# A change to a kernel

A Trainium2 kernel in Tile for eight cores. Each change is traced through the code before it is run; then its result is given, and at the end why.

## The inputs

From the reference program:

~~~python
D_MODEL = 1024
BATCH = 1
SEQ = 1024
DEPTH = 1
HD = 64
QBLK = 128
A_GROUPS = 3
A_HEADS = 8
A_PATTERNS = ((128, 1), (512, 4), (2048, 16))
A_QKV_W = A_GROUPS * A_HEADS * HD
BRANCH_W = A_HEADS * HD
B_HEADS = 8
B_KV = 2
NSA_CMP_BLK = 32
NSA_CMP_STRIDE = 16
NSA_CMP_HIDDEN = 256
NSA_SEL_BLK = 64
NSA_N_SEL = 16
NSA_WINDOW = 512
C_HEADS = 8
C_KV = 2
C_WINDOW = 128
N_BRANCH = 3
DEEPNORM_ALPHA = (2 * DEPTH) ** 0.25
DEEPNORM_BETA = (8 * DEPTH) ** -0.25
LN_EPS = 1e-5
NEG = -1e30
FORCE_SCORE = 1e4
ATTN_SCALE = HD ** -0.5
IN_WIDTHS = (A_QKV_W, A_QKV_W, A_QKV_W, BRANCH_W,
             B_HEADS * HD, B_KV * HD, B_KV * HD, B_KV * HD, B_KV * HD, B_KV * HD, B_KV * HD,
             BRANCH_W, B_HEADS * 3,
             C_HEADS * HD, C_KV * HD, C_KV * HD, BRANCH_W,
             N_BRANCH * D_MODEL)
IN_COLS = sum(IN_WIDTHS)
kernel_name = "hybrid_dilated_nsa_swa_gated_deepnorm"
_drawn_inputs = setup_float32
def setup_float32(seed: int = 0) -> dict:
    key = jax.random.key(0)
    ks = jax.random.split(key, 11)
    x = jax.random.normal(ks[0], (BATCH, SEQ, D_MODEL), jnp.float32)
    w_in = jax.random.normal(ks[1], (DEPTH, D_MODEL, IN_COLS), jnp.float32) * D_MODEL ** -0.5
    b_in = 0.02 * jax.random.normal(ks[2], (DEPTH, IN_COLS), jnp.float32)
    w_cmp1 = jax.random.normal(ks[3], (DEPTH, 2, NSA_CMP_BLK * HD, NSA_CMP_HIDDEN), jnp.float32) * (NSA_CMP_BLK * HD) ** -0.5
    w_cmp2 = jax.random.normal(ks[4], (DEPTH, 2, NSA_CMP_HIDDEN, HD), jnp.float32) * NSA_CMP_HIDDEN ** -0.5
    cmp_pos = 0.02 * jax.random.normal(ks[5], (DEPTH, 2, NSA_CMP_BLK, HD), jnp.float32)
    sinks = 0.5 * jax.random.normal(ks[6], (DEPTH, C_HEADS), jnp.float32)
    w_branch = jax.random.normal(ks[7], (DEPTH, N_BRANCH, BRANCH_W, D_MODEL), jnp.float32) * (BRANCH_W ** -0.5 * DEEPNORM_BETA)
    w_out = jax.random.normal(ks[8], (DEPTH, D_MODEL, D_MODEL), jnp.float32) * (D_MODEL ** -0.5 * DEEPNORM_BETA)
    ln_g = 1.0 + 0.02 * jax.random.normal(ks[9], (DEPTH, D_MODEL), jnp.float32)
    ln_b = 0.02 * jax.random.normal(ks[10], (DEPTH, D_MODEL), jnp.float32)
    return {"x": x, "w_in": w_in, "b_in": b_in, "w_cmp1": w_cmp1, "w_cmp2": w_cmp2,
            "cmp_pos": cmp_pos, "sinks": sinks, "w_branch": w_branch, "w_out": w_out,
            "ln_g": ln_g, "ln_b": ln_b}
def setup_float32(seed=0):
    import zlib
    import numpy as np
    out = dict(_drawn_inputs(seed))
    spreads = {}
    factors = {'b_in': 8.0, 'cmp_pos': 64.0, 'sinks': 23.617, 'ln_g': 8.107, 'ln_b': 8.315}
    for name, (base, spread) in spreads.items():
        noise = np.random.default_rng([zlib.crc32(name.encode()), seed]).standard_normal(out[name].shape)
        drawn = base * np.exp(spread * noise) if base else spread * noise
        out[name] = __import__('jax').numpy.asarray(drawn.astype(out[name].dtype))
    for name, factor in factors.items():
        out[name] = (out[name] * factor).astype(out[name].dtype)
    return out
def setup_inputs():
    return {k: jnp.asarray(v).astype(jnp.bfloat16) for k, v in setup_float32(0).items()}
~~~

## The kernel

This version passes the check below. Parts that the changes do not touch are left out, as marked.

~~~python
import math
import ml_dtypes
import numpy as np
import concourse.bass as bass
from concourse import mybir
from concourse.replica_groups import logical_to_physical_core_id
from concourse.libnrt import CoreAddress, get_dma_mask_from_physical
from concourse.kernels.custom_comms.mesh import tile_mesh_allgather_device, tile_mesh_alltoall_device
BF = mybir.dt.bfloat16
F32 = mybir.dt.float32
ACTF = mybir.ActivationFunctionType
ALU = mybir.AluOpType
AX = mybir.AxisListType
PSUM = bass.MemoryType.PSUM
GROUPS = [list(range(8))]
BIG = 1e30
ALPHA = 2.0 ** 0.25
def input_shard_spec():
    return {}
def _bf(a):
    return np.asarray(a, np.float32).astype(ml_dtypes.bfloat16)
def _pieces(v):
    v = np.asarray(v, np.float64)
    out = []
    for _ in range(3):
        p = _bf(v).astype(np.float64)
        out.append(p)
        v = v - p
    return out
# ... lines 30 to 61 left out
        def akeys(g, diag):
            k = np.zeros((64, 1024))
            k[0] = -1.0
            k[1 + 3 * g:4 + 3 * g] = 1.0
            for i, p in enumerate(_pieces(sa[g] * t)):
                k[10 + i] = p
            if g == 2:
                k[13] = -BIG * (1 - par)
                k[14] = -BIG * par
            if diag:
                k[15 + 16 * g:31 + 16 * g] = late(fold[g])
            return k
        def bkeys(pos, diag=False):
            k = np.zeros((64, len(pos)))
            k[0] = -1.0
            k[1:4] = 1.0
            for i, p in enumerate(_pieces(sb * pos)):
                k[4 + i] = p
            if diag:
                k[7:23] = late(t)
            return k
# ... lines 83 to 118 left out
def kernel(tc, ins, outs):
    nc = tc.nc
    C = {k: nc.inline_tensor(v, name=f"cst_{k}") for k, v in _constants().items()}
# ... lines 122 to 124 left out
    mm = nc.tensor.matmul
    PE, DVE = mybir.EngineType.PE, mybir.EngineType.DVE
    with tc.tile_pool(name="sb", bufs=1) as sb, tc.tile_pool(name="ps", bufs=2, space=PSUM) as ps:
        def T(shape, dt, name, tag=None, bufs=None):
            return sb.tile(shape, dt, name=name, tag=tag or name, bufs=bufs)
        def pmm(name, shape=(128, 512), dt=F32):
            return ps.tile(list(shape), dt, name=name, tag="mm", bufs=2)
        def ps2(name):
            return ps.tile([128, 1024], F32, name=name, tag="s2", bufs=2)
        def pacc(name):
            return ps.tile([128, 512], F32, name=name, tag="acc", bufs=2)
        def ptile(name, dt=BF):
            return T([128, 1024], dt, name, tag="P", bufs=12)
        def vt(out, a, b, op):
            nc.vector.tensor_tensor(out, a, b, op)
# ... lines 140 to 144 left out
        ident = T([128, 128], BF, "ident")
# ... lines 146 to 156 left out
        def shared_col(c):
            return qa * (c[1] - c[0]) + qb_ * (c[2] - c[0]) + qc * (c[3] - c[1] - c[2] + c[0]) + kv64 + c[0]
        sh = [shared_col((5888, 5632, 7576, 6016)), shared_col((6144, 5760, 7448, 6272))]
        def ldw(dst, col, width=64):
            nc.sync.dma_start(out=dst, in_=wr[:, :, bass.ds(col, width)])
# ... lines 162 to 202 left out
        NCOL = [3072, 4608, 6400, 7704]
# ... lines 204 to 209 left out
        D = T([128, 1024], F32, "D", tag="t4a")
# ... lines 211 to 219 left out
        def amask(ap, width, base, cm, step, fill=-BIG):
            nc.gpsimd.affine_select(out=ap, in_=ap, pattern=[[step, width]], compare_op=ALU.is_ge, fill=fill,
                                    base=base, channel_multiplier=cm)
# ... lines 223 to 247 left out
        def tmul(pair, hf):
            hs = slice(hf * 512, hf * 512 + 512)
            pp = pmm(f"pp{pair}{hf}")
            for k in range(8):
                mm(pp[:], lhsT=Wt[:, k, pair, :], rhs=xT[:, k, hs], start=k == 0, stop=k == 7)
            return pp
# ... lines 254 to 261 left out
        pb2 = ps.tile([128, 1024], BF, name="pb2", tag="acc", bufs=2)
# ... lines 263 to 269 left out
        def tproj(pair, o, hf, extra=None, before=None):
            hs = slice(hf * 512, hf * 512 + 512)
            pp = before or tmul(pair, hf)
            if extra is not None:
                extra(pp, hs)
            nc.scalar.activation(o[:, hs], pp[:], ACTF.Identity, bias=biasS[:, pair:pair + 1], scale=sl[:, 5 + pair:6 + pair])
        def gather(dst, src, stream=None):
            tile_mesh_allgather_device(tc, dst, src, "R p f -> S p R f", replica_groups=GROUPS, stream=stream)
        CB = [ptile("CB0"), ptile("CB1")]
        def cbs(pp, hs):
            for u in range(2):
                vt(CB[u][:, hs].rearrange("p (j s) -> p j s", s=16), pp[:].rearrange("p (j s) -> p j s", s=16),
                   posb[:, 16 * u:16 * u + 16].unsqueeze(1).to_broadcast([128, 32, 16]), ALU.add)
        KVs = ptile("KVs")
        for hf in range(2):
# ... lines 285 to 291 left out
        def amax(pt, width, table, s, i):
            nc.vector.tensor_tensor_reduce(out=junk[:, 0:width], in0=pt, in1=table, scale=1.0, scalar=-3.0e38,
                                           op0=ALU.add, op1=ALU.max, accum_out=mst[:, s, i:i + 1])
        def g1(ap, r, lo, n):
            return ap[:, 4 * lo + r:4 * (lo + n - 1) + r + 1:4]
        def g2(ap, c):
            return ap[:, c:1024:8]
        Qa = T([128, 1024], BF, "Qa")
        Ka = T([128, 1024], BF, "Ka")
        for hf in range(2):
            tproj(0, Qa, hf)
        for hf in range(2):
            tproj(1, Ka, hf)
        def maxA(b):
            s0, s1 = pacc(f"a0s{b}"), ps2(f"a1s{b}")
            lo = max(b - 1, 0)
            wd = (b + 1 - lo) * 128
            mm(s0[:, 0:wd], lhsT=Qa[0:64, b * 128:b * 128 + 128], rhs=Ka[0:64, lo * 128:lo * 128 + wd], start=True, stop=True)
            r, ib = b // 2, b % 2
            wd1 = 128 * (ib + 1)
            mm(s1[:, 0:wd1], lhsT=g1(Qa[64:128, :], r, 128 * ib, 128), rhs=g1(Ka[64:128, :], r, 0, wd1), start=True, stop=True)
            amax(s0[:, 0:wd], wd, tA0[:, 256 - wd:256], IA0, b)
            amax(s1[:, 0:wd1], wd1, tA1[:, 256 - wd1:256], IA1, b)
# ... lines 315 to 317 left out
        def bqdup(pp, hs):
            nc.vector.tensor_scalar(bq0[:, hs], pp[64:128, :], biasT[64:128, 3:4], 0.125, ALU.add, ALU.mult)
        for hf in range(2):
            maxA(2 * hf)
            maxA(2 * hf + 1)
            tproj(2, Qb, hf)
        for hf in range(2):
# ... lines 325 to 327 left out
        def maxA2(b):
            s0 = pacc(f"a2s{b}")
            mm(s0[:, 0:128], lhsT=g2(Qb[0:64, :], b), rhs=g2(Kb[0:64, :], b), start=True, stop=True)
            amax(s0[:, 0:128], 128, tA2[:], IA2, b)
        hx = T([128, 2, 2, 64], F32, "hx")
        ph = [pmm("phk"), pmm("phv")]
        for m in range(2):
            for p in range(32):
                for k in range(2):
                    src = CB[p // 16][64 * k:64 * k + 64, p:p + 16 * 62 + 1:16]
                    mm(ph[k][:, 64 * m:64 * m + 63], lhsT=w1[p // 16][64 * k:64 * k + 64, p % 16, m * 128:m * 128 + 128],
                       rhs=src, start=p == 0, stop=p == 31)
                if p % 8 == 7:
                    maxA2(4 * m + p // 8)
        for k in range(2):
            nc.scalar.copy(hx[:, k, :, 0:63], ph[k][:, 0:128].rearrange("p (m j) -> p m j", m=2)[:, :, 0:63])
        hv = hx[:].rearrange("p k m j -> p (k m) j")[:, :, 0:63]
        hu = T([128, 4, 63], F32, "hu")
        vt(hu[:], hv, hv, ALU.mult)
        nc.vector.tensor_scalar(hu[:], hu[:], 0.044715, 1.0, ALU.mult, ALU.add)
        vt(hu[:], hu[:], hv, ALU.mult)
        nc.scalar.activation(hu[:], hu[:], ACTF.Tanh, scale=math.sqrt(2.0 / math.pi))
        hg = T([128, 4, 63], BF, "hg")
        nc.vector.scalar_tensor_tensor(hg[:], hu[:], 1.0, hv, ALU.add, ALU.mult)
        VT = ptile("VT")
        for hf in range(2):
            tproj(4, VT, hf)
        pk = pacc("pk")
        for m in range(2):
            mm(pk[0:64, 0:63], lhsT=w2[:, 0, m, :], rhs=hg[:, m, :], start=m == 0, stop=m == 1)
        CM = T([64, 130], BF, "CM")
        nc.gpsimd.memset(CM[:], 1.0)
        nc.vector.tensor_scalar(CM[:, 0:63], pk[0:64, 0:63], 0.5, None, ALU.mult)
        pk2 = pacc("pk2")
        for m in range(2):
            mm(pk2[0:63, 0:64], lhsT=hg[:, 2 + m, :], rhs=w2[:, 1, m, :], start=m == 0, stop=m == 1)
        nc.vector.tensor_scalar(CM[0:63, 64:128], pk2[0:63, 0:64], 0.5, None, ALU.mult)
        CMr = T([64, 8, 130], BF, "CMr")
        gather(CMr[:], CM[:])
        Kc = T([128, 1024], BF, "Kc")
        CV = T([128, 1024], BF, "CV")
        VS = ptile("VS")
        KA = T([128, 5184], BF, "KA")
# ... lines 371 to 380 left out
        KC = T([64, 130], BF, "KC")
        VC = KC[:, 64:129]
        nc.sync.dma_start(out=KC[:], in_=CMr[:, bass.ds(kv * 4 + 1, 1), :].rearrange("p o f -> p (o f)"))
        wm = T([128, 3, 8, 128], BF, "wm", tag="M6")
        for br in range(3):
            ldw(wm[:, br], pid * 128 + (8216 + 1024 * br), 128)
        wb = []
        for br in range(3):
            t = T([128, 4, 1024], BF, f"wb{br}", tag="w8", bufs=3)
            nc.sync.dma_start(out=t[:], in_=ins["w_branch"][0, br].rearrange("(t p) c -> p t c", p=128))
            wb.append(t)
        wo = T([128, 8, 1024], BF, "wo", tag="K16")
        nc.sync.dma_start(out=wo[:], in_=ins["w_out"][0].rearrange("(t p) c -> p t c", p=128))
# ... lines 394 to 405 left out
        NV = T([128, 8, 4, 65], BF, "NV")
        nc.gpsimd.memset(NV[:, :, :, 64:65], 1.0)
        G = T([128, 8, 195], BF, "G")
        MGs = [late[:, 1536 * h_:1536 * h_ + 1536].rearrange("p (s b t) -> p s b t", s=8, b=3) for h_ in range(2)]
        def filler():
            for b in range(8):
                pn = pmm(f"pn{b}")
                for k in range(8):
                    mm(pn[:, 0:259], lhsT=xT[:, k, b * 128:b * 128 + 128], rhs=Wn[:, k, :], start=k == 0, stop=k == 7)
                vt(NV[:, b, 0, 0:64], pn[:, 0:64], biasN[:, 0:64], ALU.add)
                vt(G[:, b, :], pn[:, 64:259], biasN[:, 64:259], ALU.add)
                yield
            for hf in range(2):
                for br in range(3):
                    pg = pmm(f"pg{br}{hf}")
                    for k in range(8):
                        mm(pg[:], lhsT=wm[:, br, k, :], rhs=xT[:, k, hf * 512:hf * 512 + 512], start=k == 0, stop=k == 7)
                    nc.scalar.activation(MGs[hf][:, :, br, :], pg[:].rearrange("p (s t) -> p s t", s=8),
                                         ACTF.Tanh, bias=biasM[:, br:br + 1], scale=0.5)
                    yield
        filler_it = filler()
        def fill(n=1):
            for _ in range(n):
                next(filler_it, None)
        mf = T([128, 16], BF, "mf")
        nc.vector.tensor_copy(mf[:], mst[:, IA1:IA2 + 1, :].rearrange("p s i -> p (s i)"))
        pj = pacc("pj")
        for b4 in range(4):
            mm(pj[:, 8 * b4:8 * b4 + 8], lhsT=selm[:, b4, :], rhs=mf[:, 0:8], start=True, stop=True)
        for b in range(8):
            mm(pj[:, 32 + 8 * b:40 + 8 * b], lhsT=selm[:, 4 + b, :], rhs=mf[:, 8:16], start=True, stop=True)
        mj = T([128, 96], F32, "mj")
        vt(mj[:, 0:32].rearrange("p (b r i) -> p b r i", b=4, r=4),
# ... lines 439 to 443 left out
        nc.vector.tensor_reduce(mk[:, 0, :].rearrange("p (i b) -> p i b", i=2),
                                mj[:, 0:32].rearrange("p (b r i) -> p i b r", b=4, r=4), axis=AX.X, op=ALU.add)
        nc.vector.tensor_reduce(mk[:, 1, :], mj[:, 32:96].rearrange("p (b c) -> p b c", b=8), axis=AX.X, op=ALU.add)
        vt(mk[:, 0, :], mk[:, 0, :], mk[:, 1, :], ALU.max)
        vt(mA[:, :, 0], mk[:, 0, :], mst[:, IA0, :], ALU.max)
        fill(2)
        V12 = T([128, 16, 65], BF, "V12")
        nc.gpsimd.memset(V12[:, :, 64:65], 1.0)
        pv = pmm("pv", (128, 16, 64), BF)
        for i in range(8):
            nc.tensor.transpose(pv[:, i], g1(VT[0:64, :], i // 2, 128 * (i % 2), 128), ident[0:64, 0:64])
        nc.scalar.copy(V12[:, 0:8, 0:64], pv[:, 0:8])
        pv2 = pmm("pv2", (128, 16, 64), BF)
        for i in range(8):
            nc.tensor.transpose(pv2[:, i], g2(VT[64:128, :], i), ident[64:128, 64:128])
        nc.scalar.copy(V12[:, 8:16, 0:64], pv2[:, 0:8])
        QA = T([128, 1024], BF, "QA")
        pq = pmm("pqa", (128, 1024), BF)
        for b in range(8):
            nc.tensor.transpose(pq[0:64, b * 128:b * 128 + 128], mA[:, b, :], ident[:])
            nc.tensor.transpose(pq[64:128, b * 128:b * 128 + 128], mA[:, b, :], ident[:])
        nc.scalar.copy(QA[:, 0:512], pq[:, 0:512])
        nc.vector.tensor_copy(QA[:, 512:1024], pq[:, 512:1024])
        def maxC(b):
            s1 = pacc(f"cs{b}")
            lo = max(b - 1, 0)
            wd = (b + 1 - lo) * 128
            mm(s1[:, 0:wd], lhsT=Qb[64:128, b * 128:b * 128 + 128], rhs=CV[64:128, lo * 128:lo * 128 + wd], start=True, stop=True)
            amax(s1[:, 0:wd], wd, tC[:, 256 - wd:256], IC, b)
        def pmask(ap, pattern, base, cm):
            nc.gpsimd.affine_select(out=ap, in_=ap, pattern=pattern, compare_op=ALU.is_ge, fill=0.0,
                                    base=base, channel_multiplier=cm)
        started = [False, False]
        def pvA(bank, out, lhsT, rhs, last):
            mm(out, lhsT=lhsT, rhs=rhs, start=not started[bank], stop=last, skip_group_check=True)
            started[bank] = True
        def emit(groups):
            for ops in groups:
                for (o, kl, ql, parts) in ops:
                    mm(o, lhsT=kl, rhs=ql, start=True, stop=False, skip_group_check=True)
                for (o, kl, ql, parts) in ops:
                    for n_, (po, ka_, qa_) in enumerate(parts):
                        mm(po, lhsT=ka_, rhs=qa_, start=False, stop=n_ == len(parts) - 1, skip_group_check=True)
        def aug2(o, kdiag, kplain, q, wd):
            parts = [(o[:, 0:128], kdiag, q[:, 0:128])]
            if wd > 128:
                parts.append((o[:, 128:wd], kplain, q[:, 128:wd]))
            return parts
        pA0, pA1 = [], []
        for st in range(2):
            s0, s1 = ps2(f"A0p{st}"), ps2(f"A1p{st}")
            ops = [[], []]
            for j in range(4 * st, 4 * st + 4):
                wd = 256 if j < 7 else 128
                o = s0[:, (j % 4) * 256:(j % 4) * 256 + wd]
                js = slice(j * 128, j * 128 + 128)
                ops[0].append((o, Ka[0:64, js], Qa[0:64, j * 128:j * 128 + wd],
                               aug2(o, KA[0:64, 1024 + j * 128:1152 + j * 128], KA[0:64, js], QA[0:64, j * 128:j * 128 + wd], wd)))
            for rr in range(2):
                r = 2 * st + rr
                for kb in range(2):
                    wd = 256 - 128 * kb
                    o = s1[:, rr * 512 + 256 * kb:rr * 512 + 256 * kb + wd]
                    ops[1].append((o, g1(Ka[64:128, :], r, 128 * kb, 128), g1(Qa[64:128, :], r, 128 * kb, wd),
                                   aug2(o, g1(KA[64:128, 1024:2048], r, 128 * kb, 128), g1(KA[64:128, 0:1024], r, 128 * kb, 128),
                                        g1(QA[64:128, :], r, 128 * kb, wd), wd)))
            emit(zip(*ops))
            t0 = ptile(f"PA0{st}")
            t1 = ptile(f"PA1{st}")
            n0 = 1024 if st == 0 else 896
            nc.scalar.activation(t0[:, 0:n0], s0[:, 0:n0], ACTF.Exp)
            v = t1[:].rearrange("p (r c) -> p r c", r=2)
            nc.scalar.activation(v[:, :, 0:384], s1[:].rearrange("p (r c) -> p r c", r=2)[:, :, 0:384], ACTF.Exp)
            v0 = t0[:].rearrange("p (j c) -> p j c", c=256)
            no = 4 if st == 0 else 3
            pmask(v0[:, :, 0:128], [[0, 4], [1, 128]], 0, -1)
            pmask(v0[:, 0:no, 128:256], [[0, no], [-1, 128]], 0, 1)
            v1 = t1[:].rearrange("p (r k c) -> p r k c", r=2, k=4)
            pmask(v1[:, :, 0:3:2, :], [[0, 2], [0, 2], [1, 128]], 0, -1)
            pmask(v1[:, :, 1, :], [[0, 2], [-1, 128]], 0, 1)
            pA0.append(t0)
            pA1.append(t1)
            for i in range(4):
                maxC(4 * st + i)
                if i % 2:
                    fill()
        s0 = ps2("A2p")
        for c in range(8):
            o = s0[:, c * 128:c * 128 + 128]
            mm(o, lhsT=g2(Kb[0:64, :], c), rhs=g2(Qb[0:64, :], c), start=True, stop=False)
            mm(o, lhsT=g2(KA[0:64, 2048:3072], c), rhs=g2(QA[0:64, :], c), start=False, stop=True)
        pA2 = ptile("PA2")
        nc.scalar.activation(pA2[:], s0[:], ACTF.Exp)
        pmask(pA2[:].rearrange("p (c q) -> p c q", c=8), [[0, 8], [1, 128]], 0, -1)
        fill(2)
        Tg = late[:, 3072:4632].rearrange("p (b c) -> p b c", b=8)
        nc.scalar.activation(Tg, G[:], ACTF.Tanh, scale=0.5)
        nc.vector.scalar_tensor_tensor(G[:, :, 0:192], Tg[:, :, 0:192], 1.0, G[:, :, 0:192], ALU.add, ALU.mult)
        gc = T([128, 3, 8], F32, "gc")
        nc.vector.tensor_scalar(gc[:], Tg[:, :, 192:195].rearrange("p b i -> p i b"), 0.25, 0.25, ALU.mult, ALU.add)
        pv = pmm("pvb", (128, 8, 128), BF)
        for b in range(8):
            nc.tensor.transpose(pv[:, b], VS[:, b * 128:b * 128 + 128], ident[:])
        nc.scalar.copy(NV[:, :, 1:3, 0:64], pv[:].rearrange("p b (s c) -> p b s c", s=2))
        pv = pmm("pvc", (128, 8, 128), BF)
        for b in range(8):
            nc.tensor.transpose(pv[:, b, 0:64], CV[0:64, b * 128:b * 128 + 128], ident[0:64, 0:64])
        nc.scalar.copy(NV[:, :, 3, 0:64], pv[:, :, 0:64])
        pc = pmm("pc")[:].rearrange("p (b j) -> p b j", b=8)
        for b in range(8):
            mm(pc[:, b, 0:63], lhsT=bq0[:, b * 128:b * 128 + 128], rhs=KC[:, 0:63], start=True, stop=True)
        vt(tP[:, :, 0:63], tP[:, :, 0:63], pc[:, :, 0:63], ALU.add)
        nc.vector.tensor_reduce(mst[:, IP, :], tP[:, :, 0:63], axis=AX.X, op=ALU.max)
        nc.vector.memset(mst[0:31, IP, 0:1], 0.0)
        sinkf = T([128, 1], F32, "sinkf")
        nc.vector.tensor_copy(sinkf[:], sink[:])
        nc.vector.tensor_scalar(mst[:, IC, :], mst[:, IC, :], sinkf[:], None, ALU.max)
        nc.vector.tensor_copy(mB2[:, :, 0], mst[:, IP, :])
        nc.vector.tensor_copy(mB2[:, :, 64], mst[:, IC, :])
        es = T([128, 8], F32, "es")
        nc.scalar.activation(es[:], mB2[:, :, 64], ACTF.Exp, bias=sinkf[:], scale=-1.0)
        accA = [pacc("accA0"), pacc("accA1")]
        for j in range(8):
            t0 = pA0[j // 4]
            for qb in (j, j + 1):
                if qb > 7:
                    continue
                col = (j % 4) * 256 + (qb - j) * 128
                pvA(qb // 4, accA[qb // 4][0:65, (qb % 4) * 128:(qb % 4) * 128 + 128], NV[:, j, 0, :], t0[:, col:col + 128], False)
        for r in range(4):
            t1 = pA1[r // 2]
            base = (r % 2) * 512
            for (kb, qb, col) in ((0, 0, 0), (0, 1, 128), (1, 1, 256)):
                pvA(qb, accA[qb][0:65, r:512:4], V12[:, r * 2 + kb, :], t1[:, base + col:base + col + 128], False)
        for c in range(8):
            for hf in range(2):
                pvA(hf, accA[hf][0:65, c:512:8], V12[:, 8 + c, :], pA2[:, c * 128 + hf * 64:c * 128 + hf * 64 + 64], c == 7)
        yA = late[0:65, 4640:5664]
        nc.scalar.copy(yA[:, 0:512], accA[0][0:65, :])
        nc.vector.tensor_copy(yA[:, 512:1024], accA[1][0:65, :])
        def maxB(b):
            s0, s1 = ps2(f"ss{b}"), ps2(f"sw{b}")
            lo = max(b - 4, 0)
            wS, wW = (b + 1) * 128, (b + 1 - lo) * 128
            for c in range(0, wS, 512):
                n = min(512, wS - c)
                mm(s0[:, c:c + n], lhsT=bq0[:, b * 128:b * 128 + 128], rhs=Kc[0:64, c:c + n], start=True, stop=True)
                if c < wW:
                    n = min(512, wW - c)
                    mm(s1[:, c:c + n], lhsT=Kb[64:128, b * 128:b * 128 + 128],
                       rhs=Kc[64:128, lo * 128 + c:lo * 128 + c + n], start=True, stop=True)
            amax(s0[:, 0:wS], wS, tB[:, 1024 - wS:1024], IS, b)
            amax(s1[:, 0:wW], wW, tW[:, 640 - wW:640], IW, b)
        order = tc.manual_schedule(engines={PE})
        order.__enter__()
        maxB(0)
        pya = pmm("pya", (128, 8, 128), BF)
        for b in range(8):
            nc.tensor.transpose(pya[:, b, 0:65], yA[:, b * 128:b * 128 + 128], ident[0:65, 0:65])
        maxB(1)
        YT = [T([64, 8, 192], BF, "YT0"), T([64, 8, 192], BF, "YT1")]
        def gated(hf, br, src, wts):
            for ph_ in range(2):
                pr = slice(64 * ph_, 64 * ph_ + 64)
                vt(YT[hf][:, ph_::2, 64 * br:64 * br + 64], src[pr], wts[pr], ALU.mult)
        rA = T([128, 8, 1], F32, "rA")
        nc.vector.reciprocal(rA[:], pya[:, :, 64:65])
        wA = T([128, 8, 64], F32, "wA", tag="P", bufs=12)
        nc.vector.scalar_tensor_tensor(wA[:], G[:, :, 0:64], 0.5, rA[:].to_broadcast([128, 8, 64]), ALU.mult, ALU.mult)
        for hf in range(2):
            gated(hf, 0, pya[:, 4 * hf:4 * hf + 4, 0:64], wA[:, 4 * hf:4 * hf + 4])
        QB2 = T([128, 1024], BF, "QB2")
        pq = pmm("pQB2", (128, 1024), BF)
        for b in range(8):
            nc.tensor.transpose(pq[:, b * 128:b * 128 + 128], mB2[:, b, :], ident[:])
        nc.scalar.copy(QB2[:], pq[:])
        maxB(2)
        fill()
        maxB(3)
        def qb1(hf):
            bs_ = slice(4 * hf, 4 * hf + 4)
            nc.vector.tensor_copy(mB1[:, bs_, 0], mst[:, IS, bs_])
            nc.vector.tensor_copy(mB1[:, bs_, 64], mst[:, IW, bs_])
        QB1 = [T([128, 512], BF, "QB10"), T([128, 512], BF, "QB11")]
        def qb1t(hf):
            pq = pmm(f"pQB1{hf}", (128, 1024), BF)
            for b in range(4):
                nc.tensor.transpose(pq[:, b * 128:b * 128 + 128], mB1[:, 4 * hf + b, :], ident[:])
            nc.scalar.copy(QB1[hf][:], pq[:, 0:512])
        qb1(0)
        pC = [ptile("PC0"), ptile("PC1")]
        pP = ptile("PP")
        def scoreC(st):
            s0 = pacc(f"Cp{st}")
            ops = []
            for j in range(2 * st, 2 * st + 2):
                wd = 256 if j < 7 else 128
                o = s0[:, (j % 2) * 256:(j % 2) * 256 + wd]
                ko = 3072 + j * 128
                ops.append([(o, CV[64:128, j * 128:j * 128 + 128], Qb[64:128, j * 128:j * 128 + wd],
                             aug2(o, KA[64:128, 1024 + ko:1152 + ko], KA[64:128, ko:ko + 128], QB2[64:128, j * 128:j * 128 + wd], wd))])
            if st % 2 == 0:
                hs = slice(256 * st, 256 * st + 512)
                s1 = pmm(f"cp{st}")
                ops[0].append((s1[0:63, :], KC[:, 0:63], bq0[:, hs], [(s1[0:63, :], KA[0:64, 5120:5183], QB2[0:64, hs])]))
            emit(ops)
            t0 = pC[st // 2]
            c0 = 512 * (st % 2)
            n0 = 512 if st < 3 else 384
            nc.scalar.activation(t0[:, c0:c0 + n0], s0[:, 0:n0], ACTF.Exp)
            if st % 2 == 0:
                nc.scalar.activation(pP[0:63, hs], s1[0:63, :], ACTF.Exp)
            if st % 2:
                v0 = t0[:].rearrange("p (j c) -> p j c", c=256)
                no = 4 if st == 1 else 3
                pmask(v0[:, :, 0:128], [[0, 4], [1, 128]], 0, -1)
                pmask(v0[:, 0:no, 128:256], [[0, no], [-1, 128]], -1, 1)
            if st == 3:
                pmask(pP[0:63, :], [[1, 1024]], -31, -16)
        U = [T([128, 4, 64], F32, f"U{hf}") for hf in range(2)]
        def valuesC(hf):
            acc = pmm(f"accC{hf}")
            for q in range(4):
                qb = 4 * hf + q
                ks = [j for j in (qb - 1, qb) if j >= 0]
                for j in ks:
                    col = (j % 4) * 256 + (qb - j) * 128
                    mm(acc[:, q * 65:q * 65 + 65], lhsT=pC[j // 4][:, col:col + 128], rhs=NV[:, j, 3, :], start=j == ks[0], stop=j == ks[-1])
            av = acc[:, 0:260].rearrange("p (q c) -> p q c", c=65)
            rc = T([128, 4, 1], F32, f"rcC{hf}")
            vt(rc[:], av[:, :, 64:65], es[:, 4 * hf:4 * hf + 4].unsqueeze(2), ALU.add)
            nc.vector.reciprocal(rc[:], rc[:])
            wc = T([128, 4, 64], F32, f"wC{hf}")
            nc.vector.scalar_tensor_tensor(wc[:], G[:, 4 * hf:4 * hf + 4, 128:192], 0.5, rc[:].to_broadcast([128, 4, 64]), ALU.mult, ALU.mult)
            gated(hf, 2, av[:, :, 0:64], wc)
        def valuesP(hf):
            acc = pmm(f"accP{hf}")
            for q in range(4):
                qb = 4 * hf + q
                mm(acc[:, q * 65:q * 65 + 65], lhsT=pP[0:63, qb * 128:qb * 128 + 128], rhs=VC[0:63], start=True, stop=True)
            av = acc[:, 0:260].rearrange("p (q c) -> p q c", c=65)
            rc = T([128, 4, 1], F32, f"rcP{hf}")
            nc.vector.tensor_scalar(rc[:], av[:, :, 64:65], 1e-30, None, ALU.max)
            nc.vector.reciprocal(rc[:], rc[:])
            vt(rc[:], rc[:], gc[:, 0, 4 * hf:4 * hf + 4].unsqueeze(2), ALU.mult)
            vt(U[hf][:], av[:, :, 0:64], rc[:].to_broadcast([128, 4, 64]), ALU.mult)
        pS = [[None] * 8, [None] * 8]
        pW = [[None] * 8, [None] * 8]
        tri = T([128, 2, 128], BF, "tri")
        nc.gpsimd.memset(tri[:], 1.0)
        pmask(tri[:, 0], [[1, 128]], 0, -1)
        pmask(tri[:, 1], [[-1, 128]], -1, 1)
        def maskB(hf, ap, k):
            if hf:
                vt(ap, ap, tri[:, k], ALU.mult)
            else:
                pmask(ap, [[1 - 2 * k, 128]], -k, 2 * k - 1)
        def scoreB(hf, j):
            q0 = max(j, 4 * hf)
            nS = (4 * hf + 4 - q0) * 128
            q1 = min(j + 5, 4 * hf + 4)
            nW = max(q1 - q0, 0) * 128
            diag = j >= 4 * hf
            ko = 3072 + j * 128
            if hf and j % 3 != 1:
                wide = ps2(f"SWp{j}")
                two = wide[:, 0:512], wide[:, 512:1024]
            else:
                two = pacc(f"Sp{hf}{j}"), pacc(f"Wp{hf}{j}")
            both = [(two[0], 0, nS, bq0), (two[1], 64, nW, Kb)]
            ops = []
            for (st_, pr, n, qs) in both:
                o = st_[:, 0:n]
                q = QB1[hf][pr:pr + 64, (q0 - 4 * hf) * 128:(q0 - 4 * hf) * 128 + n]
                kp = KA[pr:pr + 64, ko:ko + 128]
                ops.append((o, Kc[pr:pr + 64, j * 128:j * 128 + 128], qs[pr:pr + 64, q0 * 128:q0 * 128 + n],
                            aug2(o, KA[pr:pr + 64, 1024 + ko:1152 + ko], kp, q, n) if diag else [(o, kp, q)]))
            emit([ops])
            pair = ptile(f"PB{hf}{j}")
            for (st_, pr, n, _), lst, nm in zip(both, (pS, pW), "SW"):
                t = pair[:, 0:512] if nm == "S" else pair[:, 512:1024]
                nc.scalar.activation(t[:, 0:n], st_[:, 0:n], ACTF.Exp)
                if diag:
                    maskB(hf, t[:, 0:128], 0)
                if nm == "W" and j + 4 < 8 and q1 == j + 5:
                    maskB(hf, t[:, n - 128:n], 1)
                lst[hf][j] = (t, q0)
        def valuesB(hf):
            acc = ps2(f"accB{hf}")
            for si, (lst, win) in enumerate(((pS, 99), (pW, 4))):
                for q in range(4):
                    qb = 4 * hf + q
                    ks = list(range(max(0, qb - win), qb + 1))
                    for k in ks:
                        t, q0 = lst[hf][k]
                        mm(acc[:, si * 512 + q * 65:si * 512 + q * 65 + 65], lhsT=t[:, (qb - q0) * 128:(qb - q0) * 128 + 128],
                           rhs=NV[:, k, 1 + si, :], start=k == ks[0], stop=k == ks[-1])
                av = acc[:, si * 512:si * 512 + 260].rearrange("p (q c) -> p q c", c=65)
                rc = T([128, 4, 1], F32, f"rcB{hf}{si}")
                nc.vector.reciprocal(rc[:], av[:, :, 64:65])
                vt(rc[:], rc[:], gc[:, 1 + si, 4 * hf:4 * hf + 4].unsqueeze(2), ALU.mult)
                for q in range(4):
                    nc.vector.scalar_tensor_tensor(U[hf][:, q], av[:, q, 0:64], rc[:, q], U[hf][:, q], ALU.mult, ALU.add)
                yield
            gated(hf, 1, U[hf][:], G[:, 4 * hf:4 * hf + 4, 64:128])
        YR = [T([64, 3, 8, 64], BF, "YR0", tag="tB"), T([64, 3, 8, 64], BF, "YR1", tag="selm")]
        def exchange(hf):
            tile_mesh_alltoall_device(tc, YR[hf][:], YT[hf][:].rearrange("p s (b f) -> p s b f", b=3), "R p S b f -> S p b R f",
                                      replica_groups=GROUPS, stream=f"y{hf}")
        MG = [T([128, 8, 3, 64], BF, "MG0", tag="Wn"), T([128, 8, 3, 64], BF, "MG1", tag="M6")]
        def exchange_gates(hf):
            tile_mesh_alltoall_device(tc, MG[hf][:].rearrange("p s b t -> p s (b t)"), MGs[hf].rearrange("p s b t -> p s (b t)"),
                                      replica_groups=GROUPS, stream=f"m{hf}")
        scoreC(0)
        scoreC(1)
        maxB(4)
        fill()
        qb1t(0)
        scoreC(2)
        scoreC(3)
        maxB(5)
        scoreB(0, 0)
        valuesC(0)
        valuesC(1)
        scoreB(0, 1)
        maxB(6)
        fill()
        exchange_gates(0)
        valuesP(0)
        valuesP(1)
        scoreB(0, 2)
        maxB(7)
        scoreB(0, 3)
        qb1(1)
        fill()
        qb1t(1)
        for _ in valuesB(0):
            pass
        exchange(0)
        for j in range(8):
            scoreB(1, j)
            if j in (1, 3):
                fill()
            if j == 3:
                exchange_gates(1)
        order.__exit__(None, None, None)
        og = xT[:, 0:7].rearrange("p a b -> p (a b)").rearrange("p (h r c) -> p h r c", h=2, r=7)
        r = T([128, 2, 512], F32, "r", tag="t4a")
        cst = T([128, 1], F32, "cstt")
        nc.gpsimd.memset(cst[:], -0.5)
        def received(hf):
            yT = T([128, 12, 64], BF, f"yT{hf}")
            py = pmm(f"py{hf}", (128, 16, 64), BF)
            for br in range(3):
                for p in range(4):
                    i = br * 4 + p
                    nc.tensor.transpose(py[:, i], YR[hf][:, br, 2 * p:2 * p + 2, :], ident[0:64, 0:64])
            nc.scalar.copy(yT[:, 0:6], py[:, 0:6])
            if hf:
                nc.vector.tensor_copy(yT[:, 6:12], py[:, 6:12])
            else:
                nc.scalar.copy(yT[:, 6:12], py[:, 6:12])
            return yT
        def branch(hf, yT, between=None):
            MT = T([128, 8, 64], BF, f"MT{hf}")
            for t in range(2):
                pz = ps2(f"pz{hf}{t}")
                for g in range(2):
                    pg = pz[:, 512 * g:512 * g + 384].rearrange("p (c b t) -> p c b t", c=2, b=3)
                    c0 = 4 * t + 2 * g
                    for c in range(2):
                        ct = c0 + c
                        for br in range(3):
                            for k in range(4):
                                mm(pg[:, c, br], lhsT=wb[br][:, k, ct * 128:ct * 128 + 128], rhs=yT[:, br * 4 + k], start=k == 0, stop=k == 3)
                    zg = T([128, 2, 3, 64], F32, f"zg{hf}{c0}", tag="zg", bufs=2)
                    nc.vector.scalar_tensor_tensor(zg[:], MG[hf][:, c0:c0 + 2], 1.0, pg, ALU.add, ALU.mult)
                    nc.gpsimd.tensor_tensor(zg[:, :, 0], zg[:, :, 0], zg[:, :, 1], ALU.add)
                    nc.gpsimd.tensor_tensor(MT[:, c0:c0 + 2], zg[:, :, 0], zg[:, :, 2], ALU.add)
                    if between is not None:
                        next(between, None)
            return MT
        def project(hf, MT):
            for c in range(2):
                po = pacc(f"po{hf}{c}")
                for ct in range(8):
                    for f in range(2):
                        w0 = f * 512 + 256 * c
                        mm(po[64 * f:64 * f + 64, 0:256], lhsT=MT[:, ct], rhs=wo[:, ct, w0:w0 + 256],
                           start=ct == 0, stop=ct == 7, skip_group_check=True)
                yield po
        def to_root(hf, src):
            with tc.collective(replica_groups=GROUPS, shared_outs=[og[:, hf]], sems=1, stream=f"o{hf}") as cc:
                for arm in tc.SwitchCoreId([mybir.EngineType.Pool], n=128):
                    rank = arm.logical % 8
                    chip = arm.logical - rank
                    def phys(r_):
                        return logical_to_physical_core_id(chip + r_, arm.node_id_4)
                    root = CoreAddress.from_physical(phys(0))
                    if rank:
                        cc.remote_dma(og[:, hf, rank - 1, :], src, remote_sem=cc.sems[0], pid=root.pnc, routing_id=root.rid,
                                      dma_engine_mask=get_dma_mask_from_physical(arm.pa.phys, phys(0)))
                    else:
                        cc.wait_entry_barrier(synchronizes=[])
                        n_inc = sum(get_dma_mask_from_physical(phys(r_), phys(0)).bit_count() for r_ in range(1, 8))
                        cc.wait_inc(cc.sems[0], n_inc, acquire=[og[:, hf]])
        def norm(hf, pos):
            rh = r[:, hf]
            st_ = T([128, 2, 6], F32, f"st{hf}")
            for c in range(2):
                po = next(pos)
                cs_ = slice(256 * c, 256 * c + 256)
                nc.vector.scalar_tensor_tensor(rh[:, cs_], po[:, 0:256], 0.5, rh[:, cs_], ALU.mult, ALU.add)
                nc.vector.bn_stats(st_[:, c], rh[:, cs_])
                if not hf:
                    yield
            mv = T([128, 3], F32, f"mv{hf}")
            nc.vector.bn_aggr(mv[:, 0:2], st_[:])
            vt(mv[:, 2:3], mv[:, 0:1], mv[:, 0:1], ALU.mult)
            pm = pmm(f"pm{hf}")
            mm(pm[:, 0:3], lhsT=cross[:], rhs=mv[:], start=True, stop=True)
            ms = T([128, 3], F32, f"ms{hf}")
            nc.vector.tensor_copy(ms[:], pm[:, 0:3])
            rs = T([128, 1], F32, f"rs{hf}")
            nc.vector.scalar_tensor_tensor(rs[:], ms[:, 0:1], ms[:, 0:1], ms[:, 2:3], ALU.mult, ALU.subtract)
            nc.vector.scalar_tensor_tensor(rs[:], ms[:, 1:2], 1e-5, rs[:], ALU.add, ALU.subtract)
            nc.gpsimd.tensor_tensor(rs[:], rs[:], cst[:], ALU.pow)
            yield
            o = T([128, 512], BF, f"o{hf}")
            nc.vector.scalar_tensor_tensor(rh, rh, ms[:, 0:1], gl[:], ALU.subtract, ALU.mult)
            nc.vector.scalar_tensor_tensor(o[:], rh, rs[:], bl[:], ALU.mult, ALU.add)
            to_root(hf, o[:])
            for f in range(2):
                fs = slice(512 * f, 512 * f + 512)
                nc.sync.dma_start(out=outs[0][0][512 * hf:512 * hf + 64, fs], in_=o[64 * f:64 * f + 64, :])
                nc.sync.dma_start(out=outs[0][0][512 * hf + 64:512 * hf + 512, fs].rearrange("(r p) c -> p r c", p=64),
                                  in_=og[64 * f:64 * f + 64, hf])
        for hf in range(2):
            nc.gpsimd.tensor_scalar(r[:, hf], xo[:, hf], ALPHA, None, ALU.mult)
        with tc.manual_schedule(engines={PE, DVE}):
            vb = valuesB(1)
            next(vb)
            y0 = received(0)
            for _ in vb:
                pass
            exchange(1)
            p0 = project(0, branch(0, y0))
            p00 = next(p0)
            y1 = received(1)
            n0 = norm(0, iter([p00, next(p0)]))
            M1 = branch(1, y1, n0)
            for _ in n0:
                pass
            for _ in norm(1, project(1, M1)):
                pass
~~~

## The check

Each version is built for the chip and then run in the instruction-level simulator with its race detector on. The run must end, and the outputs must be finite and agree with the reference within bounds. A version can fail by a data race, a semaphore race, a deadlock, NaN or inf, wrong values, a read of memory that it has not written, or a refusal by the build. The simulator fills memory that was never written with NaN and refuses most reads of bytes that still belong to an earlier tile. Tile gives a tile its slot at its first write; tiles of one tag take their slots in the order in which the code first writes them, while other ready work may be reordered; a deadlock over slots is found when the kernel is built.

## Change 1, to the kernel above

~~~diff
--- before.py
+++ after.py
@@ -538,7 +538,8 @@
         fill(2)
         Tg = late[:, 3072:4632].rearrange("p (b c) -> p b c", b=8)
         nc.scalar.activation(Tg, G[:], ACTF.Tanh, scale=0.5)
-        nc.vector.scalar_tensor_tensor(G[:, :, 0:192], Tg[:, :, 0:192], 1.0, G[:, :, 0:192], ALU.add, ALU.mult)
+        nc.gpsimd.tensor_scalar(Tg[:, :, 0:192], Tg[:, :, 0:192], 1.0, None, ALU.add)
+        nc.gpsimd.tensor_tensor(G[:, :, 0:192], Tg[:, :, 0:192], G[:, :, 0:192], ALU.mult)
         gc = T([128, 3, 8], F32, "gc")
         nc.vector.tensor_scalar(gc[:], Tg[:, :, 192:195].rearrange("p b i -> p i b"), 0.25, 0.25, ALU.mult, ALU.add)
         pv = pmm("pvb", (128, 8, 128), BF)
@@ -729,16 +730,16 @@
                     maskB(hf, t[:, n - 128:n], 1)
                 lst[hf][j] = (t, q0)
         def valuesB(hf):
-            acc = ps2(f"accB{hf}")
             for si, (lst, win) in enumerate(((pS, 99), (pW, 4))):
+                acc = pacc(f"accB{hf}{si}")
                 for q in range(4):
                     qb = 4 * hf + q
                     ks = list(range(max(0, qb - win), qb + 1))
                     for k in ks:
                         t, q0 = lst[hf][k]
-                        mm(acc[:, si * 512 + q * 65:si * 512 + q * 65 + 65], lhsT=t[:, (qb - q0) * 128:(qb - q0) * 128 + 128],
+                        mm(acc[:, q * 65:q * 65 + 65], lhsT=t[:, (qb - q0) * 128:(qb - q0) * 128 + 128],
                            rhs=NV[:, k, 1 + si, :], start=k == ks[0], stop=k == ks[-1])
-                av = acc[:, si * 512:si * 512 + 260].rearrange("p (q c) -> p q c", c=65)
+                av = acc[:, 0:260].rearrange("p (q c) -> p q c", c=65)
                 rc = T([128, 4, 1], F32, f"rcB{hf}{si}")
                 nc.vector.reciprocal(rc[:], av[:, :, 64:65])
                 vt(rc[:], rc[:], gc[:, 1 + si, 4 * hf:4 * hf + 4].unsqueeze(2), ALU.mult)
@@ -754,6 +755,33 @@
         def exchange_gates(hf):
             tile_mesh_alltoall_device(tc, MG[hf][:].rearrange("p s b t -> p s (b t)"), MGs[hf].rearrange("p s b t -> p s (b t)"),
                                       replica_groups=GROUPS, stream=f"m{hf}")
+        yTs, MTs = [], [T([128, 8, 64], BF, f"MT{hf}") for hf in range(2)]
+        def received(hf):
+            yT = T([128, 12, 64], BF, f"yT{hf}")
+            py = pmm(f"py{hf}", (128, 16, 64), BF)
+            for br in range(3):
+                for p in range(4):
+                    i = br * 4 + p
+                    nc.tensor.transpose(py[:, i], YR[hf][:, br, 2 * p:2 * p + 2, :], ident[0:64, 0:64])
+            if hf:
+                nc.scalar.copy(yT[:, 0:6], py[:, 0:6])
+                nc.vector.tensor_copy(yT[:, 6:12], py[:, 6:12])
+            else:
+                nc.vector.tensor_copy(yT[:], py[:, 0:12])
+            yTs.append(yT)
+        def branch(hf, g):
+            yT = yTs[hf]
+            pz = pmm(f"pz{hf}{g}") if g % 2 else ps2(f"pz{hf}{g}")
+            pg = pz[:, 0:384].rearrange("p (c b t) -> p c b t", c=2, b=3)
+            for c in range(2):
+                ct = 2 * g + c
+                for br in range(3):
+                    for k in range(4):
+                        mm(pg[:, c, br], lhsT=wb[br][:, k, ct * 128:ct * 128 + 128], rhs=yT[:, br * 4 + k], start=k == 0, stop=k == 3)
+            zg = T([128, 2, 3, 64], F32, f"zg{hf}{g}", tag="zg", bufs=2)
+            nc.vector.scalar_tensor_tensor(zg[:], MG[hf][:, 2 * g:2 * g + 2], 1.0, pg, ALU.add, ALU.mult)
+            nc.gpsimd.tensor_tensor(zg[:, :, 0], zg[:, :, 0], zg[:, :, 1], ALU.add)
+            nc.gpsimd.tensor_tensor(MTs[hf][:, 2 * g:2 * g + 2], zg[:, :, 0], zg[:, :, 2], ALU.add)
         scoreC(0)
         scoreC(1)
         maxB(4)
@@ -786,43 +814,13 @@
                 fill()
             if j == 3:
                 exchange_gates(1)
+            if j == 5:
+                received(0)
         order.__exit__(None, None, None)
         og = xT[:, 0:7].rearrange("p a b -> p (a b)").rearrange("p (h r c) -> p h r c", h=2, r=7)
         r = T([128, 2, 512], F32, "r", tag="t4a")
         cst = T([128, 1], F32, "cstt")
         nc.gpsimd.memset(cst[:], -0.5)
-        def received(hf):
-            yT = T([128, 12, 64], BF, f"yT{hf}")
-            py = pmm(f"py{hf}", (128, 16, 64), BF)
-            for br in range(3):
-                for p in range(4):
-                    i = br * 4 + p
-                    nc.tensor.transpose(py[:, i], YR[hf][:, br, 2 * p:2 * p + 2, :], ident[0:64, 0:64])
-            nc.scalar.copy(yT[:, 0:6], py[:, 0:6])
-            if hf:
-                nc.vector.tensor_copy(yT[:, 6:12], py[:, 6:12])
-            else:
-                nc.scalar.copy(yT[:, 6:12], py[:, 6:12])
-            return yT
-        def branch(hf, yT, between=None):
-            MT = T([128, 8, 64], BF, f"MT{hf}")
-            for t in range(2):
-                pz = ps2(f"pz{hf}{t}")
-                for g in range(2):
-                    pg = pz[:, 512 * g:512 * g + 384].rearrange("p (c b t) -> p c b t", c=2, b=3)
-                    c0 = 4 * t + 2 * g
-                    for c in range(2):
-                        ct = c0 + c
-                        for br in range(3):
-                            for k in range(4):
-                                mm(pg[:, c, br], lhsT=wb[br][:, k, ct * 128:ct * 128 + 128], rhs=yT[:, br * 4 + k], start=k == 0, stop=k == 3)
-                    zg = T([128, 2, 3, 64], F32, f"zg{hf}{c0}", tag="zg", bufs=2)
-                    nc.vector.scalar_tensor_tensor(zg[:], MG[hf][:, c0:c0 + 2], 1.0, pg, ALU.add, ALU.mult)
-                    nc.gpsimd.tensor_tensor(zg[:, :, 0], zg[:, :, 0], zg[:, :, 1], ALU.add)
-                    nc.gpsimd.tensor_tensor(MT[:, c0:c0 + 2], zg[:, :, 0], zg[:, :, 2], ALU.add)
-                    if between is not None:
-                        next(between, None)
-            return MT
         def project(hf, MT):
             for c in range(2):
                 po = pacc(f"po{hf}{c}")
@@ -881,18 +879,23 @@
         for hf in range(2):
             nc.gpsimd.tensor_scalar(r[:, hf], xo[:, hf], ALPHA, None, ALU.mult)
         with tc.manual_schedule(engines={PE, DVE}):
+            branch(0, 0)
             vb = valuesB(1)
             next(vb)
-            y0 = received(0)
+            branch(0, 1)
             for _ in vb:
                 pass
             exchange(1)
-            p0 = project(0, branch(0, y0))
+            branch(0, 2)
+            branch(0, 3)
+            p0 = project(0, MTs[0])
             p00 = next(p0)
-            y1 = received(1)
+            received(1)
             n0 = norm(0, iter([p00, next(p0)]))
-            M1 = branch(1, y1, n0)
+            for g in range(4):
+                branch(1, g)
+                next(n0, None)
             for _ in n0:
                 pass
-            for _ in norm(1, project(1, M1)):
+            for _ in norm(1, project(1, MTs[1])):
                 pass
~~~

### Trace

1. The hunks, in order.
 - Gate product: one DVE `scalar_tensor_tensor` becomes two Pool ops, an in-place add on `Tg[:, :, 0:192]` and a product into `G[:, :, 0:192]`.
 - `valuesB`: one two-bank `ps2` accumulator (tag `s2`) becomes one `pacc` tile per `si` (tag `acc`).
 - `received`, `branch` and `MTs` are defined earlier; `branch` now handles one group `g`, with `pz` from `s2` for even g and from `mm` for odd g; `received(0)` copies on DVE alone.
 - `received(0)` is called after `scoreB(1, 5)` under the PE order.
 - The old definitions are removed.
 - Tail: `branch(0, g)` is interleaved with `valuesB(1)`, and `norm(0)` is stepped between `branch(1, g)` calls.

2. Gate hunk. Are the Pool operands legal? `Tg` is a view of `late` and `G` is an SBUF tile, so no PSUM is involved. The form with `None` as second scalar also appears in `nc.gpsimd.tensor_scalar(r[:, hf], xo[:, hf], ALPHA, None, ALU.mult)`. The two Pool ops touch the same partitions in each core's share, so the Trainium skill's GPSIMD warning about a different core's partitions is not met, and Tile tracks the dependency in any case.

3. Does `gc` see altered gates? It reads `Tg[:, :, 192:195]`; the in-place add writes columns 0 to 191 of each block. The sets are disjoint. `yA` begins at `late` column 4640, while `Tg` ends at 4632, and `MGs` ends at 3072. No overlap.

4. Does the split lose too much accuracy? `Tg` is a slice of the same tile as `yA`, which is transposed with the bf16 `ident`, so the sum 1 + tanh is now rounded to bf16. Near 2 that is a relative error of at most about 2^-8; near 0 the sum keeps the tanh rounding already present. `G` is bf16 before and after, so this adds one ordinary rounding to a gate. It is small, though the bound of the check is not printed.

5. `valuesB` banks. A `pacc` tile is 128 x 512 fp32, one bank. The four slices are q*65 to q*65+65, ending at 260. For hf=0, q=0 there is a single k=0 with start and stop; q=3 runs k=0..3. Each group closes before the next starts, so a later start, which by the Trainium skill's PSUM page clears the bits but not the data, harms no open sum. `av` reads 0:260, all written.

6. Slots of tag `acc`, hf=0. The order is Sp03, Wp03, accB00, accB01, Sp11, Wp11. accB00 needs the exp of Sp03; accB01 needs the exp of Wp03; Sp11 needs the DVE reads of accB00. Those reads need `gc` and `U[0]`, both from earlier work (`U[0]` from `valuesP(0)`). No read depends on a later PE instruction.
 For hf=1 the order is Sp17, Wp17, accB10, accB11, po00, po01, po10, po11. po00 waits for the si=0 DVE reads of accB10, which stand before it in DVE order. po10 waits for norm(0)'s first read of po00, emitted after `branch(1, 0)`. All earlier.

7. Names at first use. `received` and `branch` use `YR`, `MG`, `wb`, `ident` and `pmm`, all defined above the insertion. `yTs` gets index 0 at j=5 and index 1 at `received(1)`, before `branch(1, 0)`. `MT0` and `MT1` have separate tags and the old shape. Each `branch(hf, g)` writes chunks 2g and 2g+1: g=0 writes 0,1; g=2 writes 4,5; g=3 writes 6,7. All eight are filled before `project`.

8. Could `received(0)` at j=5 stall PE for ever? It reads `YR[0]`, filled by `exchange(0)`, which needs `YT[0]` from every core. Branch 0 comes from `pya`, branch 2 from `valuesC(0)`, branch 1 from `valuesB(0)`; all stand before the loop on PE. For hf=1 `maskB` takes the `vt` path, so Pool has no mask waiting on a later score. `exchange_gates(1)` on Pool needs `MGs[1]`.
 Fill count: 2 + 4 + 2 = 8 pn blocks, then 9, 10, 11 before `exchange_gates(0)`, 12 after `maxB(7)`, 13 at j=1, 14 at j=3. All 14 are issued before j=5, so either Pool order of the exchanges can finish.

9. Tag `mm`. After the last `pg21` come py0, pz01, pz03, py1, pz11, pm0, pz13, pm1. py0 is emptied by one DVE copy of 12 x 64 bf16 elements, and all twelve transposes wrote them. pz03 reuses py0's slot, which the copy has freed. py1 waits for pz01's `zg` read; pz13 waits for pz11's. Each reader precedes the new writer in DVE order.

10. Tag `s2`. Wide scores occur for j = 0, 2, 3, 5, 6; then pz00, pz02, pz10, pz12. pz00 takes the slot of j=5 after its two exps; pz02 takes that of j=6. pz10 and pz12 follow the DVE reads of pz00 and pz02. Only columns 0:384 are written and read, 1536 bytes in one bank.

11. Tail order on DVE. `branch(0, 0)` waits on `MG[0]` (`exchange_gates(0)`) and on PE's products, which wait on the yT0 copy. That copy was traced earlier and depends only on py0. `norm(0)` has yields after c=0, after c=1 and after the pow, so the four `next(n0, None)` calls run it through `to_root(0)`; the default absorbs the end. pm0 stands after `branch(1, 2)` on both PE and DVE. The `zg` rotation waits only on the Pool adds of two groups back; those adds need no later DVE result.

12. Does `exchange(1)` close a cycle? `gated(1, 1)` ends `valuesB(1)` before `branch(0, 2)`, so `YT[1]` completes without `received(1)`. The Pool adds may be delayed behind a remote wait, but every core's send is already fed.

13. Forecast: no fault emerged. The riskiest new access is the PE read of `YR[0]` between score blocks; it is closed by `exchange(0)` standing after `valuesB(0)` and before the loop, and by all fills being issued by j=3. The remaining doubt is the extra bf16 rounding and hidden scheduling. The version should pass.

Verdict before the run: it passes the check (chance of passing: 83 in 100).

### Result

The version passed the check.

## Why change 1 passed

A near version was refused by the build:

~~~text
ValueError: I-1015: Engine Pool is invalid for TensorScalarPtr instruction. Must be DVE. A scalar_tensor_tensor runs only on the Vector engine (DVE), and the compiler refuses the program. Use nc.vector.scalar_tensor_tensor
~~~

From that version to this one:

~~~diff
--- before.py
+++ after.py
@@ -539,5 +539,6 @@
         Tg = late[:, 3072:4632].rearrange("p (b c) -> p b c", b=8)
         nc.scalar.activation(Tg, G[:], ACTF.Tanh, scale=0.5)
-        nc.gpsimd.scalar_tensor_tensor(G[:, :, 0:192], Tg[:, :, 0:192], 1.0, G[:, :, 0:192], ALU.add, ALU.mult)
+        nc.gpsimd.tensor_scalar(Tg[:, :, 0:192], Tg[:, :, 0:192], 1.0, None, ALU.add)
+        nc.gpsimd.tensor_tensor(G[:, :, 0:192], Tg[:, :, 0:192], G[:, :, 0:192], ALU.mult)
         gc = T([128, 3, 8], F32, "gc")
         nc.vector.tensor_scalar(gc[:], Tg[:, :, 192:195].rearrange("p b i -> p i b"), 0.25, 0.25, ALU.mult, ALU.add)
~~~

The place most easily broken is the gate product moved to Pool. The near version wrote it as one `nc.gpsimd.scalar_tensor_tensor(...)`, and the build refused it: "Engine Pool is invalid for TensorScalarPtr instruction. Must be DVE." The rule comes from that message. The two versions differ only there: this version splits the work into `nc.gpsimd.tensor_scalar(Tg[:, :, 0:192], ..., 1.0, None, ALU.add)` and `nc.gpsimd.tensor_tensor(G[:, :, 0:192], ...)`. Both forms already stand on Pool in the passing kernel: `nc.gpsimd.tensor_scalar(r[:, hf], xo[:, hf], ALPHA, None, ALU.mult)` and `nc.gpsimd.tensor_tensor(zg[:, :, 0], ...)`.

The split must also keep the values. The first op overwrites `Tg` in place, but `gc` reads only `Tg[:, :, 192:195]`, outside the 192 columns changed. The product then reads the sum, which Tile orders after the add. Both operands are SBUF views, so the Trainium skill's PSUM rule that GpSimd cannot touch PSUM is respected. The original fused form remained legal because it ran on DVE. The pass does not show how either op behaves on a chip (not run).

The trace in hindsight. Step 2 decided it, though it cites a Pool precedent only for `tensor_scalar`; the `zg` adds give the one for `tensor_tensor`. Two steps have false words. Step 6: po00 waits for reads "which stand before it in DVE order"; po00 is written by PE matmuls and has no place in DVE order, and the reads precede it in code. Step 9: "Each reader precedes the new writer in DVE order"; py1's first six blocks are read by `nc.scalar.copy(yT[:, 0:6], py[:, 0:6])`, and the new writers are PE instructions. The conclusions stand. Step 4 took the dtype of `late` from other uses, as its allocation is left out. The pass settles the doubts over rounding and hidden scheduling in the simulator.

To carry over. When a fused DVE op is moved to Pool, check that the build allows that exact instruction there, and if it is split in place, check that later reads of the overwritten buffer, apart from the split's own second op, use other columns.
